# A change to a kernel

A Trainium2 kernel in Tile. Each change is traced through the code before it is run; then its result is given, and at the end why.

## The inputs

From the reference program:

~~~python
D_MODEL = 1024
BATCH = 1
SEQ = 2048
DEPTH = 1
CHUNK = 64
N_MIXERS = 2
N_POOL_LAYERS = (DEPTH + N_MIXERS - 1) // N_MIXERS
N_GLA_LAYERS = DEPTH // N_MIXERS
POOL_WIDTH = D_MODEL
POOL_WINDOWS = (2, 4, 8, 16)
POOL_GROUPS = len(POOL_WINDOWS)
POOL_GROUP_DIM = POOL_WIDTH // POOL_GROUPS
GLA_HEADS = 4
GLA_KEY_WIDTH = D_MODEL // 2
GLA_VALUE_WIDTH = D_MODEL
GLA_HEAD_K = GLA_KEY_WIDTH // GLA_HEADS
GLA_HEAD_V = GLA_VALUE_WIDTH // GLA_HEADS
GLA_GATE_RANK = 16
GLA_GATE_NORMALIZER = 16.0
GLA_IN_WIDTH = 2 * GLA_KEY_WIDTH + 2 * GLA_VALUE_WIDTH + GLA_GATE_RANK
RMS_EPS = 1e-6
GRID_W = 64
NA_W = D_MODEL // 2
NA_HEAD_DIM = 64
NA_HEADS = NA_W // NA_HEAD_DIM
NA_KH = 8
NA_KW = 16
ML_W = D_MODEL // 2
ML_HEADS = 4
ML_HEAD_DIM = ML_W // ML_HEADS
MIX_W = NA_W + ML_W
ML_CHUNK = 64
CONV_W = 5
EPS = 1e-6
IN_SPLITS = (NA_W,) * 4 + (ML_W,) * 5 + (ML_HEADS,) * 4
IN_W = 4 * NA_W + 5 * ML_W + 4 * ML_HEADS
_drawn_inputs = setup_inputs
def setup_inputs(seed=0):
    out = dict(first_inputs(seed))
    for name, value in second_inputs(seed + 1).items():
        if name != "x":
            out[name + "_2"] = value
    return out
def setup_inputs(seed=0):
    import zlib
    import numpy as np
    out = dict(_drawn_inputs(seed))
    spreads = {}
    factors = {'norm_w': 3.917,
     'pool_group_b': 5.295,
     'final_norm_w': 2.858,
     'b_ada_2': 4.042,
     'norm_w_2': 2.854,
     'conv_b_2': 64.0,
     'rpb_2': 8.0,
     'ml_norm_w_2': 3.64}
    for name, (base, spread) in spreads.items():
        noise = np.random.default_rng([zlib.crc32(name.encode()), seed]).standard_normal(out[name].shape)
        drawn = base * np.exp(spread * noise) if base else spread * noise
        out[name] = __import__('jax').numpy.asarray(drawn.astype(out[name].dtype))
    for name, factor in factors.items():
        out[name] = (out[name] * factor).astype(out[name].dtype)
    return out
~~~

## The kernel

This version passes the check below. Parts that the changes do not touch are left out, as marked.

~~~python
from contextlib import ExitStack, contextmanager
import numpy as np
import concourse.bass as bass
from concourse import mybir
F32 = mybir.dt.float32
F32R = mybir.dt.float32r
I32 = mybir.dt.int32
AF = mybir.ActivationFunctionType
ALU = mybir.AluOpType
PSUM = bass.MemoryType.PSUM
DRAM = bass.MemoryType.DRAM
T = 2048
D = 1024
HT = 1024
NEG = -1.0e30
EPS = 1e-6
EMC = 4.0 * float(np.sqrt(128.0))
V_NW, V_GB, V_PS, V_FW, V_NW2, V_FN2 = 0, 8, 16, 24, 32, 40
V_BADA = 48
V_BIN = 72
V_CW = 96
V_CB = 136
V_MLN = 144
NV = 148
C_ID, C_MF, C_MB, C_CORR = 0, 128, 256, 384
C_CM = 384 + 64
NCST = C_CM + 80
CM_COLS = ([i * 128 for i in range(8)] + [1536 + i * 128 for i in range(4)]
           + [2048 + i * 128 for i in range(8)] + [4096 + i * 128 for i in range(4)])
CMQ, CMK, CMZ, CMM, CMY = 0, 4, 8, 12, 20
KR0 = (0, 4, 12, 20)
NKR = (12, 16, 16, 12)
KC0 = (0, 8, 24, 40)
KCW = (24, 32, 32, 24)
CC = (0, 1, 1, 2)
CCW = (24, 32, 24)
def body(nc, tc, a, out):
    ctx = ExitStack()
    def pool(name, **k):
        return ctx.enter_context(tc.tile_pool(name=name, **k))
    cp = pool("const", bufs=1)
    wp = pool("wts", bufs=2)
    dp = pool("dram", bufs=1, space=DRAM)
    pacc = pool("pacc", bufs=2, space=PSUM)
    pps = pool("pps", bufs=1, space=PSUM)
    def acc():
        return pacc.tile([128, 512], F32, name="acc", tag="acc")
    @contextmanager
    def prio(base):
        old = tc.cur_priority
        tc.cur_priority = base
        yield
        tc.cur_priority = old
    def ps(tag="ps"):
        return pps.tile([128, 512], F32, name="ps", tag=tag, bufs={"ps": 3, "nst": 2, "no": 1}[tag])
    vec = cp.tile([128, NV], F32, name="vec")
    nc.sync.dma_start(vec, a["vec"])
    cst = cp.tile([128, NCST], F32, name="cst")
    nc.sync.dma_start(cst, a["cst"])
    ident = cst[:, C_ID:C_ID + 128]
    ones = cp.tile([128, 128], F32, name="ones")
    nc.vector.memset(ones, 1.0)
    def col(c, n=1):
        return vec[:, c:c + n]
    d_wp = [dp.tile([128, 8, 128], F32, name=f"d_wp{j}") for j in range(8)]
    d_h = [[dp.tile([128, HT], F32, name=f"d_h{n}_{x}") for x in range(2)] for n in range(8)]
    d_qk = [dp.tile([128, T], F32, name=f"d_qk{i}") for i in range(8)]
    d_z = [[dp.tile([128, HT], F32, name=f"d_z{i}_{x}") for x in range(2)] for i in range(8)]
    d_ml = dp.tile([8, 128, T], F32, name="d_ml")
    d_nv = dp.tile([T, 512], F32, name="d_nv")
    d_vw = [dp.tile([32, KCW[x], 512], F32, name=f"d_vw{x}") for x in range(4)]
    d_mv = dp.tile([T, 512], F32, name="d_mv")
    d_mo = dp.tile([T, 512], F32, name="d_mo")
    d_r = [dp.tile([128, T], F32, name=f"d_r{i}") for i in range(4)]
    d_rm = dp.tile([4, 128, T], F32, name="d_rm")
    d_h1 = [dp.tile([128, 512], F32, name=f"d_h1_{c}") for c in range(16)]
    d_hs = dp.tile([T, 512], F32, name="d_hs")
    d_ui = dp.tile([128, 2, 128], F32, name="d_ui")
    d_f = [dp.tile([128, HT], F32, name=f"d_f{n}") for n in range(8)]
    d_dc = dp.tile([128, 1], F32, name="d_dc")
    d_ti = [dp.tile([8, 16, 23, CCW[x]], F32, name=f"d_ti{x}") for x in range(3)]
    d_tf = [dp.tile([8, 16, 15, CCW[x]], F32, name=f"d_tf{x}") for x in range(3)]
    mod = cp.tile([128, 24], F32, name="mod")
    cs = cp.tile([128, 8], F32, name="cs")
    def split(hi, lo, src):
        nc.scalar.copy(hi, src)
        nc.vector.tensor_tensor(out=lo, in0=src, in1=hi.bitcast(F32), op=ALU.subtract)
    def load_w(src, width=128, kparts=8):
        n = kparts * width
        raw = wp.tile([128, n], F32, name="wraw", tag="wraw", bufs=1)
        nc.sync.dma_start(raw, src)
        w = wp.tile([128, 2, kparts, width], F32R, name="whl", tag="whl")
        split(w[:, 0].rearrange("p k n -> p (k n)"), w[:, 1].rearrange("p k n -> p (k n)"), raw)
        return w
    def proj_ko(w, xs):
        ps_ = [acc(), acc()]
        for k in range(8):
            for b in range(2):
                s = slice(b * 512, b * 512 + 512)
                nc.tensor.matmul(ps_[b], w[:, 0, k], xs[k][:, 0, s], start=(k == 0), stop=False)
                nc.tensor.matmul(ps_[b], w[:, 0, k], xs[k][:, 1, s], start=False, stop=False)
                nc.tensor.matmul(ps_[b], w[:, 1, k], xs[k][:, 0, s], start=False, stop=(k == 7))
        return [(ps_[b], slice(b * 512, b * 512 + 512)) for b in range(2)]
    def proj_cm(w, xs):
        for b in range(2):
            p = acc()
            s = slice(b * 512, b * 512 + 512)
            for k in range(8):
                nc.tensor.matmul(p, w[:, 0, k], xs[k][:, 0, s], start=(k == 0), stop=False)
                nc.tensor.matmul(p, w[:, 0, k], xs[k][:, 1, s], start=False, stop=False)
                nc.tensor.matmul(p, w[:, 1, k], xs[k][:, 0, s], start=False, stop=(k == 7))
            yield p, s
    def rsqrt(pool_, v, shape, tag, last=None):
        y = pool_.tile(shape, F32, name=tag + "y", tag=tag + "y")
        t = pool_.tile(shape, F32, name=tag + "t", tag=tag + "t")
        yi = y.bitcast(I32)
        nc.vector.tensor_scalar(out=yi, in0=v.bitcast(I32), scalar1=1, scalar2=None, op0=ALU.logical_shift_right)
        nc.vector.tensor_scalar(out=yi, in0=yi, scalar1=-1.0, scalar2=float(0x5F3759DF), op0=ALU.mult, op1=ALU.add)
        for it in range(3):
            nc.vector.scalar_tensor_tensor(out=t, in0=y, scalar=-0.5, in1=y, op0=ALU.mult, op1=ALU.mult)
            nc.vector.tensor_tensor(out=t, in0=t, in1=v, op=ALU.mult)
            nc.vector.scalar_tensor_tensor(out=last if (last is not None and it == 2) else y, in0=t, scalar=1.5,
                                           in1=y, op0=ALU.add, op1=ALU.mult)
        return y if last is None else last
    def token_sums(sq, n=8):
        p = acc()
        for b in range(n):
            nc.tensor.matmul(p[:, b:b + 1], sq[:, b * 128:b * 128 + 128], ones[:, 0:1], start=True, stop=True)
        return p[:, 0:n]
    def bcast(pool_, r, dst, n=8):
        for b0 in range(0, n, 4):
            p = acc()
            for b in range(b0, b0 + 4):
                dg = pool_.tile([128, 128], F32, name="dg", tag="dg")
                nc.vector.tensor_scalar(out=dg, in0=ident, scalar1=r[:, b:b + 1], scalar2=None, op0=ALU.mult)
                nc.tensor.matmul(p[:, (b - b0) * 128:(b - b0) * 128 + 128], ones, dg, start=True, stop=True)
            nc.scalar.copy(dst[:, b0 * 128:b0 * 128 + 512], p)
    def fold(g):
        u = [bigt(), bigt()]
        gw = bigt(512).rearrange("p (c n) -> p c n", c=2)
        for c in range(2):
            nc.sync.dma_start(u[c], a["uT"][g * 2 + c])
            nc.sync.dma_start(gw[:, c], a["gw"][g * 2 + c])
        st = [bigt().rearrange("p (k n) -> p k n", n=256) for _ in range(2)]
        for k2 in range(4):
            p = ps()
            for kk in range(2):
                k = k2 * 2 + kk
                for c in range(2):
                    nc.tensor.matmul(p[:, kk * 256:kk * 256 + 256], u[c][:, k * 128:k * 128 + 128], gw[:, c],
                                     start=(c == 0), stop=(c == 1))
            nc.vector.tensor_copy(st[k2 // 2][:, (k2 % 2) * 2:(k2 % 2) * 2 + 2].rearrange("p k n -> p (k n)"), p)
        for c in range(2):
            for x in range(2):
                nc.sync.dma_start(d_wp[g * 2 + c][:, 4 * x:4 * x + 4], st[x][:, :, c * 128:c * 128 + 128])
    def ada_start(ct):
        nc.sync.dma_start(ct, bass.AP(tensor=a["c"].tensor, offset=0, ap=[[0, 128], [1, D]]))
        nc.scalar.activation(out=ct, in_=ct, func=AF.Silu)
    def ada_rows(j, ct, w):
        nc.sync.dma_start(w, a["wada"][j])
        nc.vector.tensor_tensor_reduce(out=w, in0=w, in1=ct, scale=1.0, scalar=0.0, op0=ALU.mult,
                                       op1=ALU.add, accum_out=mod[:, j:j + 1])
    def ada_end():
        nc.vector.tensor_tensor(out=mod, in0=mod, in1=col(V_BADA, 24), op=ALU.add)
        nc.vector.scalar_tensor_tensor(out=cs, in0=mod[:, 8:16], scalar=1.0, in1=col(V_NW2, 8), op0=ALU.add, op1=ALU.mult)
        nc.vector.tensor_tensor(out=cs, in0=cs, in1=col(V_FW, 8), op=ALU.mult)
    def tables(x, tb):
        if True:
            W = CCW[x]
            m0 = (0, 24, 56)[x]
            tv = tb[:, 0:23 * W].rearrange("p (a b) -> p a b", b=W)
            sh = (0, -8, -8)[x]
            for h in range(8):
                nc.sync.dma_start(tv[h * 16:h * 16 + 16, 4:19],
                                  bass.AP(tensor=a["rpb"].tensor, offset=16 + sh + 465 * h, ap=[[1, 16], [31, 15], [1, W]]))
            mk = cst[:, C_CM + m0:C_CM + m0 + W]
            nc.gpsimd.tensor_tensor(out=tv[:, 4:19], in0=tv[:, 4:19],
                                    in1=mk[:, None, :].to_broadcast([128, 15, W]), op=ALU.add)
            nc.sync.dma_start(d_tf[x].rearrange("h q r c -> (h q) (r c)"), tv[:, 4:19].rearrange("p a b -> p (a b)"))
            for r0, r1 in ((0, 7), (15, 23)):
                nc.gpsimd.memset(tv[:, r0:r1], NEG)
            nc.sync.dma_start(d_ti[x].rearrange("h q r c -> (h q) (r c)"), tv.rearrange("p a b -> p (a b)"))
    ap = pool("act", bufs=8)
    big = pool("big", bufs=5)
    def act_tile(dt=F32R):
        return ap.tile([128, 2, HT], dt, name="act", tag="act")
    def bigt(n=HT):
        return big.tile([128, HT + 16], F32, name="big", tag="big")[:, 0:n]
    tc.cur_priority = 1000000
    r1c = [cp.tile([128, 8], F32, name=f"r1c{x}") for x in range(2)]
    rrc = [cp.tile([128, 8], F32, name=f"rrc{x}") for x in range(2)]
    def h2_half(hf, rrb):
        bcast(cp, rrc[hf], rrb)
        hs = []
        for k in range(8):
            h = bigt()
            nc.sync.dma_start(h, d_h[k][hf])
            nc.vector.scalar_tensor_tensor(out=h, in0=h, scalar=cs[:, k:k + 1], in1=rrb, op0=ALU.mult, op1=ALU.mult)
            x = act_tile()
            sh = mod[:, k:k + 1]
            if k % 2 == 0:
                nc.scalar.activation(out=x[:, 0], in_=h, func=AF.Identity, bias=sh)
                nc.vector.scalar_tensor_tensor(out=x[:, 1], in0=h, scalar=sh, in1=x[:, 0].bitcast(F32),
                                               op0=ALU.add, op1=ALU.subtract)
            else:
                nc.scalar.activation(out=h, in_=h, func=AF.Identity, bias=sh)
                nc.scalar.copy(x[:, 0], h)
                nc.gpsimd.tensor_tensor(out=x[:, 1], in0=h, in1=x[:, 0].bitcast(F32), op=ALU.subtract)
            hs.append(x)
        return hs
    with tc.tile_pool(name="b1y", bufs=8) as yp, tc.tile_pool(name="b1", bufs=1) as bp:
        halo = bp.tile([128, 8, 16], F32, name="halo")
        nc.vector.memset(halo, 0.0)
        for hf in range(2):
            t0 = hf * HT
            xs = []
            ssq = bp.tile([128, HT], F32, name="ssq", tag="ssq")
            for k in range(8):
                xr = bigt()
                nc.sync.dma_start(xr, a["xT"][k][:, t0:t0 + HT])
                x = act_tile()
                nc.vector.tensor_scalar(out=x[:, 0], in0=xr, scalar1=col(V_NW + k), scalar2=None, op0=ALU.mult)
                nc.vector.scalar_tensor_tensor(out=x[:, 1], in0=xr, scalar=col(V_NW + k), in1=x[:, 0].bitcast(F32),
                                               op0=ALU.mult, op1=ALU.subtract)
                if k == 0:
                    nc.scalar.activation(out=ssq, in_=xr, func=AF.Square)
                else:
                    nc.scalar.activation(out=xr, in_=xr, func=AF.Square)
                    nc.gpsimd.tensor_tensor(out=ssq, in0=ssq, in1=xr, op=ALU.add)
                xs.append(x)
            p = token_sums(ssq)
            v = bp.tile([128, 8], F32, name="v8", tag="v8")
            nc.vector.tensor_scalar(out=v, in0=p, scalar1=1.0 / D, scalar2=EPS, op0=ALU.mult, op1=ALU.add)
            r = rsqrt(bp, v, [128, 8], "rs8")
            rbc = bp.tile([128, HT], F32, name="rbc", tag="rbc")
            bcast(bp, r, rbc)
            ys = []
            if hf == 0:
                fold(0)
            for j in range(8):
                g = j // 2
                if hf == 0 and j % 2 == 1 and g < 3:
                    fold(g + 1)
                if hf == 1:
                    if j == 0:
                        ct = bp.tile([128, HT], F32, name="ct", tag="ssq")
                        ada_start(ct)
                    for jj in range(3 * j, 3 * j + 3):
                        ada_rows(jj, ct, bigt())
                elif 1 <= j <= 3:
                    tables(j - 1, bigt())
                w = load_w(a["wgate"][j])
                sg = bp.tile([128, HT], F32, name="sg", tag="sg")
                for p, s in proj_cm(w, xs):
                    nc.vector.tensor_tensor(out=sg[:, s], in0=p, in1=rbc[:, s], op=ALU.mult)
                nc.scalar.activation(out=sg, in_=sg, func=AF.Silu)
                w = load_w(d_wp[j].rearrange("p a b -> p (a b)"))
                zt = bp.tile([128, 16 + HT], F32, name="zt", tag="zt", bufs=2)
                nc.gpsimd.tensor_copy(zt[:, 0:16], halo[:, j])
                for p, s in proj_cm(w, xs):
                    nc.vector.tensor_tensor(out=zt[:, 16 + s.start:16 + s.stop], in0=p, in1=rbc[:, s], op=ALU.mult)
                if hf == 0:
                    nc.gpsimd.tensor_copy(halo[:, j], zt[:, HT:HT + 16])
                win = 2 << g
                prev = zt
                for i in range(g + 1):
                    c0 = 16 - (win - (2 << i))
                    s = bp.tile([128, 16 + HT], F32, name="wsum", tag="wsum", bufs=2)
                    sh = 1 << i
                    nc.vector.tensor_tensor(out=s[:, c0:], in0=prev[:, c0:], in1=prev[:, c0 - sh:16 + HT - sh], op=ALU.add)
                    prev = s
                if hf == 0:
                    nc.vector.tensor_tensor(out=prev[:, 16:16 + win - 1], in0=prev[:, 16:16 + win - 1],
                                            in1=cst[:, C_CORR + 16 * g:C_CORR + 16 * g + win - 1], op=ALU.mult)
                pz = bigt()
                nc.vector.scalar_tensor_tensor(out=pz, in0=prev[:, 16:], scalar=1.0 / win, in1=zt[:, 16:],
                                               op0=ALU.mult, op1=ALU.subtract)
                nc.vector.scalar_tensor_tensor(out=pz, in0=pz, scalar=col(V_GB + j), in1=sg, op0=ALU.add, op1=ALU.mult)
                y = yp.tile([128, 2, HT], F32R, name="y", tag="y")
                nc.scalar.activation(out=y[:, 0], in_=pz, func=AF.Identity, scale=col(V_PS + j))
                nc.vector.scalar_tensor_tensor(out=y[:, 1], in0=pz, scalar=col(V_PS + j), in1=y[:, 0].bitcast(F32),
                                               op0=ALU.mult, op1=ALU.subtract)
                ys.append(y)
            if hf == 1:
                ada_end()
            ss1 = bp.tile([128, HT], F32, name="ss1", tag="ss1")
            ss2 = bp.tile([128, HT], F32, name="ss2", tag="rbc")
            for n in range(8):
                xr = bp.tile([128, 16 + HT], F32, name="xr", tag="zt", bufs=2)[:, 0:HT]
                nc.sync.dma_start(xr, a["xT"][n][:, t0:t0 + HT])
                w = load_w(a["wpo"][n])
                h = bp.tile([128, 16 + HT], F32, name="h", tag="wsum", bufs=2)[:, 0:HT]
                for p, s in proj_cm(w, ys):
                    nc.vector.tensor_tensor(out=h[:, s], in0=p, in1=xr[:, s], op=ALU.add)
                nc.sync.dma_start(d_h[n][hf], h)
                for s_, sc, sq in ((ss1, 1.0, xr), (ss2, col(V_FW + n), h)):
                    if n == 0:
                        nc.scalar.activation(out=s_, in_=h, func=AF.Square, scale=sc)
                    else:
                        nc.scalar.activation(out=sq, in_=h, func=AF.Square, scale=sc)
                        nc.gpsimd.tensor_tensor(out=s_, in0=s_, in1=sq, op=ALU.add)
            p = token_sums(ss1)
            v = bp.tile([128, 8], F32, name="v8", tag="v8")
            nc.vector.tensor_scalar(out=v, in0=p, scalar1=1.0 / D, scalar2=EPS, op0=ALU.mult, op1=ALU.add)
            r1 = r1c[hf]
            rsqrt(bp, v, [128, 8], "rs8", last=r1)
            p = token_sums(ss2)
            v = bp.tile([128, 8], F32, name="v8", tag="v8")
            nc.vector.tensor_tensor(out=v, in0=r1, in1=r1, op=ALU.mult)
            nc.vector.tensor_tensor(out=v, in0=p, in1=v, op=ALU.mult)
            nc.vector.tensor_scalar(out=v, in0=v, scalar1=1.0 / D, scalar2=EPS, op0=ALU.mult, op1=ALU.add)
            r2 = rsqrt(bp, v, [128, 8], "rs8")
            nc.vector.tensor_tensor(out=rrc[hf], in0=r1, in1=r2, op=ALU.mult)
        with prio(2000000):
            hs0 = h2_half(0, bp.tile([128, HT], F32, name="rrb", tag="sg"))
    mix = ExitStack()
    one = mix.enter_context(tc.tile_pool(name="one", bufs=1))
    nap1 = mix.enter_context(tc.tile_pool(name="na", bufs=2))
    mlp = mix.enter_context(tc.tile_pool(name="ml", bufs=2))
    carry = one.tile([128, 8, 4], F32, name="carry")
    nc.vector.memset(carry, 0.0)
    gt = one.tile([128, 2, 128], F32, name="gt")
    def cm_chunk(hf, hs, i, proj=proj_cm):
        b = col(V_BIN + i)
        pr = proj(load_w(a["wcm"][i]), hs)
        t0 = hf * HT
        if i < CMZ:
            st = bigt()
            for p, s in pr:
                if i < CMK:
                    nc.vector.tensor_scalar(out=st[:, s], in0=p, scalar1=b, scalar2=0.125, op0=ALU.add, op1=ALU.mult)
                else:
                    nc.scalar.activation(out=st[:, s], in_=p, func=AF.Identity, bias=b)
            nc.sync.dma_start(d_qk[i][:, t0:t0 + HT], st)
        elif i < CMM or i >= CMY:
            j = i - CMZ if i < CMM else 4 + i - CMY
            st = bigt()
            th = bigt()
            for p, s in pr:
                nc.scalar.activation(out=st[:, s], in_=p, func=AF.Identity, bias=b)
            nc.scalar.activation(out=th, in_=st, func=AF.Tanh, scale=0.5)
            nc.vector.scalar_tensor_tensor(out=st, in0=th, scalar=1.0, in1=st, op0=ALU.add, op1=ALU.mult)
            nc.sync.dma_start(d_z[j][hf], st)
        else:
            j = i - CMM
            n = HT + 4
            u = bigt(n if hf == 0 else n + 2)
            if hf == 0:
                nc.gpsimd.memset(u[:, 0:2], 0.0)
                o, no = 2, HT - 2
            else:
                nc.gpsimd.tensor_copy(u[:, 0:4], carry[:, j])
                nc.gpsimd.memset(u[:, HT + 4:HT + 6], 0.0)
                o, no = 4, HT + 2
            for p, s in pr:
                nc.scalar.activation(out=u[:, o + s.start:o + s.stop], in_=p, func=AF.Identity, bias=b)
            if hf == 0:
                nc.gpsimd.tensor_copy(carry[:, j], u[:, HT - 2:HT + 2])
            y = bigt(no)
            nc.vector.tensor_scalar(out=y, in0=u[:, 0:no], scalar1=col(V_CW + j), scalar2=col(V_CB + j),
                                    op0=ALU.mult, op1=ALU.add)
            for t in range(1, 5):
                nc.vector.scalar_tensor_tensor(out=y, in0=u[:, t:t + no], scalar=col(V_CW + 8 * t + j), in1=y,
                                               op0=ALU.mult, op1=ALU.add)
            nc.scalar.activation(out=u[:, 0:no], in_=y, func=AF.Tanh, scale=0.5)
            nc.vector.scalar_tensor_tensor(out=y, in0=u[:, 0:no], scalar=1.0, in1=y, op0=ALU.add, op1=ALU.mult)
            t0 = 0 if hf == 0 else HT - 2
            nc.sync.dma_start(d_ml[j][:, t0:t0 + no], y)
    TMOFF = (0, 256, 512, 768, 1040, 1296)
    def tm_chunk(hf, hs, i):
        wd = 272 if i == 3 else 256
        ws = [load_w(a[f"wtm{i}"][kh], wd, 4) for kh in range(2)]
        bb = one.tile([128, 272], F32, name="btm", tag="btm", bufs=1)
# ... lines 374 to 402 left out
    def na_pair(rb, hp, nap, nb, stag):
# ... lines 404 to 408 left out
        for hh in range(2):
            kraw = nap.tile([128, 1024], F32, name="kraw", tag="naraw", bufs=nb["naraw"])
            src = d_qk[CMK + hp][hh * 64:hh * 64 + 64, kr0 * 64:kr0 * 64 + nk]
            nc.sync.dma_start(kraw[:, 0:nk], bass.AP(tensor=src.tensor, offset=src.offset, ap=[[0, 2], [T, 64], [1, nk]]))
            qraw = nap.tile([128, 1024], F32, name="qraw", tag="naraw", bufs=nb["naraw"])
            src = d_qk[hp][hh * 64:hh * 64 + 64, rb * 512:rb * 512 + 512]
            nc.sync.dma_start(qraw[:, 0:512], bass.AP(tensor=src.tensor, offset=src.offset, ap=[[0, 2], [T, 64], [1, 512]]))
            kt = nap.tile([128, 1024], F32R, name="kt", tag="kt", bufs=nb["kt"])
# ... lines 417 to 419 left out
            qt = nap.tile([128, 2, 4, 8, 16], F32R, name="qt", tag="qt", bufs=nb["qt"])
# ... lines 421 to 426 left out
        ot = nap.tile([128, 8, 64], F32, name="ot", tag="ot", bufs=1)
        for cb in range(4):
            W = KCW[cb]
# ... lines 430 to 432 left out
            vraw = nap.tile([128, 4, 128], F32, name="vraw", tag="vraw", bufs=1)
# ... lines 434 to 436 left out
            vt = nap.tile([128, 2, 4, 128], F32R, name="vt", tag="vt", bufs=nb["vt"])
# ... lines 438 to 440 left out
            for hh in range(2):
                h = 2 * hp + hh
                bt = nap.tile([128, 512], F32, name="bt", tag="bt", bufs=nb["bt"])
# ... lines 444 to 462 left out
                sm = nap.tile([128, 4], F32, name="sm", tag="sm", bufs=4)
# ... lines 464 to 470 left out
                tp = ps("nst")
                tt = nap.tile([128, 2, 4, 128], F32R, name="tt", tag="tt", bufs=nb["tt"])
# ... lines 473 to 488 left out
    cols = [one.tile([128, 128], F32, name=f"gcol{i}") for i in range(3)]
    dec = one.tile([128, 128], F32, name="dec")
    Cst = [one.tile([128, 4, 129], F32, name=f"C{dr}") for dr in range(2)]
    v1 = [one.tile([128, 4, 129], F32, name=f"v1_{dr}") for dr in range(2)]
# ... lines 493 to 495 left out
    def ml_gates():
        if True:
            room = [mlp.tile([128, HT], F32, name="mlg", tag=t, bufs=2) for t in ("mqk", "ui", "ui")]
            used = [0]
            def t_(n, w=128, p_=128):
                k, o = divmod(used[0], HT)
                if o + w > HT:
                    k, o = k + 1, 0
                used[0] = k * HT + o + w
                return room[k][0:p_, o:o + w]
# ... lines 506 to 546 left out
            def rev(ap_):
                return bass.AP(tensor=ap_.tensor, offset=ap_.offset + 127, ap=[list(ap_.ap[0]), [-1, 128]])
            def nat(dst, fn):
                fn(dst[0:64], lambda t: t[0:64])
                fn(rev(dst[64:128]), lambda t: t[64:128])
# ... lines 552 to 567 left out
    def ml_step(dr, c, i):
        t0 = c * 128
        def rid(h):
            return dr * 64 + h * 16 + i
        qk = mlp.tile([128, 8, 128], F32, name="mqk", tag="mqk", bufs=2)
# ... lines 573 to 576 left out
        ui = mlp.tile([128, 4, 2, 128], F32, name="ui", tag="ui", bufs=2)
# ... lines 578 to 591 left out
        pp = mlp.tile([128, 4, 128], F32, name="pp", tag="pp", bufs=2)
        nc.vector.tensor_tensor(out=pp, in0=s.rearrange("p (h t) -> p h t", h=4), in1=ub, op=ALU.mult)
        ks = mlp.tile([128, 4, 128], F32, name="ks", tag="ks", bufs=2)
        nc.scalar.copy(ks.rearrange("p a b -> p (a b)"), kt)
        wv = mlp.tile([128, 4, 129], F32, name="wv", tag="wv", bufs=2)
# ... lines 597 to 616 left out
        d2 = mlp.tile([128, 4], F32, name="d2", tag="d2", bufs=2)
# ... lines 618 to 624 left out
        hs = mlp.tile([128, 512], F32, name="hs", tag="hs", bufs=2)
        first = i < 8
        if not first:
            h1 = mlp.tile([128, 512], F32, name="h1", tag="h1", bufs=1)
# ... lines 629 to 638 left out
    def ml_finish(c2):
        t0 = c2 * 256
# ... lines 641 to 645 left out
        mv = one.tile([128, 8, 2], F32, name="mv", tag="mv", bufs=2)
        hv = hs.rearrange("p c (h e) -> p (c h) e", e=128)
        for x in range(8):
            stt = one.tile([128, 6], F32, name="bst", tag="bst", bufs=4)
            nc.vector.bn_stats(out=stt, in_=hv[:, x])
            nc.vector.bn_aggr(out=mv[:, x], in_=stt)
        vr = one.tile([128, 8], F32, name="vr", tag="vr", bufs=2)
# ... lines 653 to 665 left out
        ys = []
# ... lines 667 to 680 left out
    def out_half(hf, ys, fins):
        r1b = one.tile([128, HT], F32, name="r1b", tag="r1b")
        bcast(cp, r1c[hf], r1b)
        ss = one.tile([128, HT], F32, name="fss", tag="fss")
        fin = []
        for n in range(8):
            hr = one.tile([128, HT], F32, name="hr", tag="hr", bufs=3)
            nc.sync.dma_start(hr, d_h[n][hf])
            nc.vector.scalar_tensor_tensor(out=hr, in0=hr, scalar=col(V_FW + n), in1=r1b, op0=ALU.mult, op1=ALU.mult)
            f = fins[n] if fins else hr
            for p, s in proj_cm(load_w(a["wout"][n]), ys):
                nc.vector.scalar_tensor_tensor(out=f[:, s], in0=p, scalar=mod[:, 16 + n:17 + n], in1=hr[:, s],
                                               op0=ALU.mult, op1=ALU.add)
            if fins is None:
                nc.sync.dma_start(d_f[n], f)
            if n == 0:
                nc.scalar.activation(out=ss, in_=f, func=AF.Square)
            else:
                nc.scalar.activation(out=hr, in_=f, func=AF.Square)
                nc.gpsimd.tensor_tensor(out=ss, in0=ss, in1=hr, op=ALU.add)
            fin.append(f)
        p = token_sums(ss)
        v = one.tile([128, 8], F32, name="fv8", tag="fv8")
        nc.vector.tensor_scalar(out=v, in0=p, scalar1=1.0 / D, scalar2=EPS, op0=ALU.mult, op1=ALU.add)
        r = rsqrt(one, v, [128, 8], "frs")
        rb_ = one.tile([128, HT], F32, name="rb_", tag="rb_")
        bcast(cp, r, rb_)
        for n in range(8):
            f = fin[n]
            if fins is None:
                f = one.tile([128, HT], F32, name="hr", tag="hr", bufs=3)
                nc.sync.dma_start(f, d_f[n])
            nc.vector.scalar_tensor_tensor(out=f, in0=f, scalar=col(V_FN2 + n), in1=rb_, op0=ALU.mult, op1=ALU.mult)
            nc.sync.dma_start(out[n][:, hf * HT:hf * HT + HT], f)
    def p2_main(hf, hs):
        cm_chunk(hf, hs, CMM, proj_ko)
        tm_chunk(hf, hs, 3)
        tm_chunk(hf, hs, 2)
        for i in range(CMM + 1, CMY):
            cm_chunk(hf, hs, i)
        for hp in range(4):
            cm_chunk(hf, hs, CMK + hp)
            cm_chunk(hf, hs, CMQ + hp)
        tm_chunk(hf, hs, 0)
        tm_chunk(hf, hs, 1)
        for x in range(4):
            nc.gpsimd.dma_start(d_vw[x][hf * 16:hf * 16 + 16],
                                d_nv[hf * HT:hf * HT + HT].rearrange("(r c) e -> r c e", c=64)[:, KC0[x]:KC0[x] + KCW[x]])
    def p2_fill(hf, hs):
        tm_chunk(hf, hs, 4)
        tm_chunk(hf, hs, 5)
        for i in list(range(CMZ, CMM)) + list(range(CMY, CMY + 4)):
            cm_chunk(hf, hs, i, proj_ko if i == CMY + 3 else proj_cm)
    with prio(2000000):
        p2_main(0, hs0)
    with prio(6000000):
        p2_fill(0, hs0)
    with prio(3000000):
        hs1 = h2_half(1, bigt())
        p2_main(1, hs1)
    with prio(6500000):
        p2_fill(1, hs1)
    nb1 = dict(naraw=2, kt=2, qt=2, vt=2, bt=3, tt=2)
    with prio(2500000):
        for hp in range(4):
            na_pair(0, hp, nap1, nb1, "nst")
    with prio(3400000):
        ml_gates()
    with prio(3500000):
        for i in range(16):
            ml_step(0, i, i)
            ml_step(1, 15 - i, i)
            if i % 4 == 1:
                na_pair(1, i // 4, nap1, nb1, "nst")
    mix.close()
    one = pool("fone", bufs=1)
    with tc.tile_pool(name="na2", bufs=2) as nap2:
        nb2 = dict(naraw=3, kt=3, qt=3, vt=3, bt=4, tt=3)
        with prio(7000000):
            for rb in (2, 3):
                for hp in range(4):
                    na_pair(rb, hp, nap2, nb2, "ps")
    with prio(6800000):
        for c2 in (0, 1, 2, 3, 7, 6, 5, 4):
            ml_finish(c2)
    y2p = pool("y2", bufs=8)
    tc.cur_priority = 7500000
    ys = y_half(0, lambda k: act_tile())
    ys1 = y_half(1, lambda k: y2p.tile([128, 2, HT], F32R, name="y2", tag="y2"))
    with prio(7600000):
        out_half(0, ys, None)
    tc.cur_priority = 8000000
    ft = [act_tile(F32) for _ in range(4)]
    out_half(1, ys1, [ft[n // 2][:, n % 2] for n in range(8)])
    ctx.close()
def lay(inp):
    f = lambda k: np.asarray(inp[k])
    c_ = np.ascontiguousarray
    o = {}
    o["xT"] = c_(f("x")[0].T.reshape(8, 128, T))
    W = f("pool_in_w")[0]
    ch = lambda w: c_(w.reshape(8, 128, w.shape[1] // 128, 128).transpose(2, 1, 0, 3).reshape(-1, 128, 1024))
    o["uT"] = c_(W[:, :D].T.reshape(8, 128, D))
    o["gw"] = c_(f("pool_group_w")[0].reshape(8, 128, 256))
    o["wgate"] = ch(W[:, D:])
    o["wpo"] = ch(f("pool_out_w")[0])
    wi = f("w_in_2")[0]
    o["wcm"] = ch(np.concatenate([wi[:, c:c + 128] for c in CM_COLS], axis=1))
# ... lines 789 to 826 left out
def kernel(**inputs):
    import concourse.bacc as _bacc
    import concourse.tile as _tile
    from concourse.bass_utils import run_bass_kernel_spmd as _run
    nc = _bacc.Bacc("TRN2", target_bir_lowering=False, num_devices=1)
    arrays = lay(inputs)
    a = {k: nc.dram_tensor(k, v.shape, F32, kind="ExternalInput").ap() for k, v in arrays.items()}
    out = nc.dram_tensor("outT", (8, 128, T), F32, kind="ExternalOutput").ap()
    with _tile.TileContext(nc, schedule_with_timeline_sim=True) as tc:
        body(nc, tc, a, out)
    r = _run(nc, [arrays], core_ids=[0])
    return np.ascontiguousarray(np.asarray(r.results[0]["outT"]).reshape(D, T).T)[None]
~~~

## The check

Each version is built for the chip and then run in the instruction-level simulator with its race detector on. The run must end, and the outputs must be finite and agree with the reference within bounds. A version can fail by a data race, a semaphore race, a deadlock, NaN or inf, wrong values, a read of memory that it has not written, or a refusal by the build. The simulator fills memory that was never written with NaN and refuses most reads of bytes that still belong to an earlier tile. Tile gives a tile its slot at its first write; tiles of one tag take their slots in the order in which the code first writes them, while other ready work may be reordered; a deadlock over slots is found when the kernel is built.

## Change 1, to the kernel above

~~~diff
--- before.py
+++ after.py
@@ -92,8 +92,8 @@
         w = wp.tile([128, 2, kparts, width], F32R, name="whl", tag="whl")
         split(w[:, 0].rearrange("p k n -> p (k n)"), w[:, 1].rearrange("p k n -> p (k n)"), raw)
         return w
-    def proj_ko(w, xs):
-        ps_ = [acc(), acc()]
+    def proj_ko(w, xs, tag=None):
+        ps_ = [ps(tag) if tag else acc() for _ in range(2)]
         for k in range(8):
             for b in range(2):
                 s = slice(b * 512, b * 512 + 512)
@@ -101,9 +101,9 @@
                 nc.tensor.matmul(ps_[b], w[:, 0, k], xs[k][:, 1, s], start=False, stop=False)
                 nc.tensor.matmul(ps_[b], w[:, 1, k], xs[k][:, 0, s], start=False, stop=(k == 7))
         return [(ps_[b], slice(b * 512, b * 512 + 512)) for b in range(2)]
-    def proj_cm(w, xs):
+    def proj_cm(w, xs, tag=None):
         for b in range(2):
-            p = acc()
+            p = ps(tag) if tag else acc()
             s = slice(b * 512, b * 512 + 512)
             for k in range(8):
                 nc.tensor.matmul(p, w[:, 0, k], xs[k][:, 0, s], start=(k == 0), stop=False)
@@ -122,14 +122,16 @@
             nc.vector.scalar_tensor_tensor(out=last if (last is not None and it == 2) else y, in0=t, scalar=1.5,
                                            in1=y, op0=ALU.add, op1=ALU.mult)
         return y if last is None else last
-    def token_sums(sq, n=8):
-        p = acc()
+    def token_sums(*sq, n=8, tag=None):
+        p = ps(tag) if tag else acc()
         for b in range(n):
-            nc.tensor.matmul(p[:, b:b + 1], sq[:, b * 128:b * 128 + 128], ones[:, 0:1], start=True, stop=True)
+            for x, q in enumerate(sq):
+                nc.tensor.matmul(p[:, b:b + 1], q[:, b * 128:b * 128 + 128], ones[:, 0:1], start=(x == 0),
+                                 stop=(x == len(sq) - 1))
         return p[:, 0:n]
-    def bcast(pool_, r, dst, n=8):
+    def bcast(pool_, r, dst, n=8, tag=None):
         for b0 in range(0, n, 4):
-            p = acc()
+            p = ps(tag) if tag else acc()
             for b in range(b0, b0 + 4):
                 dg = pool_.tile([128, 128], F32, name="dg", tag="dg")
                 nc.vector.tensor_scalar(out=dg, in0=ident, scalar1=r[:, b:b + 1], scalar2=None, op0=ALU.mult)
@@ -190,7 +192,6 @@
     r1c = [cp.tile([128, 8], F32, name=f"r1c{x}") for x in range(2)]
     rrc = [cp.tile([128, 8], F32, name=f"rrc{x}") for x in range(2)]
     def h2_half(hf, rrb):
-        bcast(cp, rrc[hf], rrb)
         hs = []
         for k in range(8):
             h = bigt()
@@ -211,94 +212,41 @@
     with tc.tile_pool(name="b1y", bufs=8) as yp, tc.tile_pool(name="b1", bufs=1) as bp:
         halo = bp.tile([128, 8, 16], F32, name="halo")
         nc.vector.memset(halo, 0.0)
-        for hf in range(2):
-            t0 = hf * HT
+        def x_tiles(hf):
             xs = []
-            ssq = bp.tile([128, HT], F32, name="ssq", tag="ssq")
+            sums = [bp.tile([128, HT], F32, name="ssq", tag="ssq"), bp.tile([128, HT], F32, name="ssq2", tag="sg")][:2 - hf]
             for k in range(8):
-                xr = bigt()
-                nc.sync.dma_start(xr, a["xT"][k][:, t0:t0 + HT])
                 x = act_tile()
-                nc.vector.tensor_scalar(out=x[:, 0], in0=xr, scalar1=col(V_NW + k), scalar2=None, op0=ALU.mult)
+                if hf == 0:
+                    raw = yp.tile([128, 2, HT], F32, name="xraw", tag="y")
+                    xr, sq = raw[:, 0], raw[:, 1]
+                else:
+                    xr = sq = bigt()
+                nc.sync.dma_start(xr, a["xT"][k][:, hf * HT:hf * HT + HT])
+                if hf == 0 and k % 2 == 1:
+                    nc.scalar.activation(out=x[:, 0], in_=xr, func=AF.Copy, scale=col(V_NW + k))
+                else:
+                    nc.vector.tensor_scalar(out=x[:, 0], in0=xr, scalar1=col(V_NW + k), scalar2=None, op0=ALU.mult)
                 nc.vector.scalar_tensor_tensor(out=x[:, 1], in0=xr, scalar=col(V_NW + k), in1=x[:, 0].bitcast(F32),
                                                op0=ALU.mult, op1=ALU.subtract)
-                if k == 0:
+                ssq = sums[k % len(sums)]
+                if k < len(sums):
                     nc.scalar.activation(out=ssq, in_=xr, func=AF.Square)
                 else:
-                    nc.scalar.activation(out=xr, in_=xr, func=AF.Square)
-                    nc.gpsimd.tensor_tensor(out=ssq, in0=ssq, in1=xr, op=ALU.add)
+                    nc.scalar.activation(out=sq, in_=xr, func=AF.Square)
+                    eng = nc.vector if k % len(sums) == 1 else nc.gpsimd
+                    eng.tensor_tensor(out=ssq, in0=ssq, in1=sq, op=ALU.add)
                 xs.append(x)
-            p = token_sums(ssq)
+            return xs, sums
+        def x_norm(sums, tag=None):
+            p = token_sums(*sums, tag=tag)
             v = bp.tile([128, 8], F32, name="v8", tag="v8")
             nc.vector.tensor_scalar(out=v, in0=p, scalar1=1.0 / D, scalar2=EPS, op0=ALU.mult, op1=ALU.add)
             r = rsqrt(bp, v, [128, 8], "rs8")
             rbc = bp.tile([128, HT], F32, name="rbc", tag="rbc")
-            bcast(bp, r, rbc)
-            ys = []
-            if hf == 0:
-                fold(0)
-            for j in range(8):
-                g = j // 2
-                if hf == 0 and j % 2 == 1 and g < 3:
-                    fold(g + 1)
-                if hf == 1:
-                    if j == 0:
-                        ct = bp.tile([128, HT], F32, name="ct", tag="ssq")
-                        ada_start(ct)
-                    for jj in range(3 * j, 3 * j + 3):
-                        ada_rows(jj, ct, bigt())
-                elif 1 <= j <= 3:
-                    tables(j - 1, bigt())
-                w = load_w(a["wgate"][j])
-                sg = bp.tile([128, HT], F32, name="sg", tag="sg")
-                for p, s in proj_cm(w, xs):
-                    nc.vector.tensor_tensor(out=sg[:, s], in0=p, in1=rbc[:, s], op=ALU.mult)
-                nc.scalar.activation(out=sg, in_=sg, func=AF.Silu)
-                w = load_w(d_wp[j].rearrange("p a b -> p (a b)"))
-                zt = bp.tile([128, 16 + HT], F32, name="zt", tag="zt", bufs=2)
-                nc.gpsimd.tensor_copy(zt[:, 0:16], halo[:, j])
-                for p, s in proj_cm(w, xs):
-                    nc.vector.tensor_tensor(out=zt[:, 16 + s.start:16 + s.stop], in0=p, in1=rbc[:, s], op=ALU.mult)
-                if hf == 0:
-                    nc.gpsimd.tensor_copy(halo[:, j], zt[:, HT:HT + 16])
-                win = 2 << g
-                prev = zt
-                for i in range(g + 1):
-                    c0 = 16 - (win - (2 << i))
-                    s = bp.tile([128, 16 + HT], F32, name="wsum", tag="wsum", bufs=2)
-                    sh = 1 << i
-                    nc.vector.tensor_tensor(out=s[:, c0:], in0=prev[:, c0:], in1=prev[:, c0 - sh:16 + HT - sh], op=ALU.add)
-                    prev = s
-                if hf == 0:
-                    nc.vector.tensor_tensor(out=prev[:, 16:16 + win - 1], in0=prev[:, 16:16 + win - 1],
-                                            in1=cst[:, C_CORR + 16 * g:C_CORR + 16 * g + win - 1], op=ALU.mult)
-                pz = bigt()
-                nc.vector.scalar_tensor_tensor(out=pz, in0=prev[:, 16:], scalar=1.0 / win, in1=zt[:, 16:],
-                                               op0=ALU.mult, op1=ALU.subtract)
-                nc.vector.scalar_tensor_tensor(out=pz, in0=pz, scalar=col(V_GB + j), in1=sg, op0=ALU.add, op1=ALU.mult)
-                y = yp.tile([128, 2, HT], F32R, name="y", tag="y")
-                nc.scalar.activation(out=y[:, 0], in_=pz, func=AF.Identity, scale=col(V_PS + j))
-                nc.vector.scalar_tensor_tensor(out=y[:, 1], in0=pz, scalar=col(V_PS + j), in1=y[:, 0].bitcast(F32),
-                                               op0=ALU.mult, op1=ALU.subtract)
-                ys.append(y)
-            if hf == 1:
-                ada_end()
-            ss1 = bp.tile([128, HT], F32, name="ss1", tag="ss1")
-            ss2 = bp.tile([128, HT], F32, name="ss2", tag="rbc")
-            for n in range(8):
-                xr = bp.tile([128, 16 + HT], F32, name="xr", tag="zt", bufs=2)[:, 0:HT]
-                nc.sync.dma_start(xr, a["xT"][n][:, t0:t0 + HT])
-                w = load_w(a["wpo"][n])
-                h = bp.tile([128, 16 + HT], F32, name="h", tag="wsum", bufs=2)[:, 0:HT]
-                for p, s in proj_cm(w, ys):
-                    nc.vector.tensor_tensor(out=h[:, s], in0=p, in1=xr[:, s], op=ALU.add)
-                nc.sync.dma_start(d_h[n][hf], h)
-                for s_, sc, sq in ((ss1, 1.0, xr), (ss2, col(V_FW + n), h)):
-                    if n == 0:
-                        nc.scalar.activation(out=s_, in_=h, func=AF.Square, scale=sc)
-                    else:
-                        nc.scalar.activation(out=sq, in_=h, func=AF.Square, scale=sc)
-                        nc.gpsimd.tensor_tensor(out=s_, in0=s_, in1=sq, op=ALU.add)
+            bcast(bp, r, rbc, tag=tag)
+            return rbc
+        def h_norm(hf, ss1, ss2):
             p = token_sums(ss1)
             v = bp.tile([128, 8], F32, name="v8", tag="v8")
             nc.vector.tensor_scalar(out=v, in0=p, scalar1=1.0 / D, scalar2=EPS, op0=ALU.mult, op1=ALU.add)
@@ -311,8 +259,100 @@
             nc.vector.tensor_scalar(out=v, in0=v, scalar1=1.0 / D, scalar2=EPS, op0=ALU.mult, op1=ALU.add)
             r2 = rsqrt(bp, v, [128, 8], "rs8")
             nc.vector.tensor_tensor(out=rrc[hf], in0=r1, in1=r2, op=ALU.mult)
+        def gate(hf, j, xs, rbc, pr=None):
+            sg = bp.tile([128, HT], F32, name="sg", tag="sg" if hf == 1 or j % 2 == 0 else "ssq")
+            for p, s in pr or proj_cm(load_w(a["wgate"][j]), xs):
+                nc.vector.tensor_tensor(out=sg[:, s], in0=p, in1=rbc[:, s], op=ALU.mult)
+            nc.scalar.activation(out=sg, in_=sg, func=AF.Silu)
+            return sg
+        def pooled(hf, j, xs, rbc, sg):
+            g = j // 2
+            w = load_w(d_wp[j].rearrange("p a b -> p (a b)"))
+            zt = bp.tile([128, 16 + HT], F32, name="zt", tag="zt", bufs=2)
+            nc.gpsimd.tensor_copy(zt[:, 0:16], halo[:, j])
+            for p, s in proj_cm(w, xs):
+                nc.vector.tensor_tensor(out=zt[:, 16 + s.start:16 + s.stop], in0=p, in1=rbc[:, s], op=ALU.mult)
+            if hf == 0:
+                nc.gpsimd.tensor_copy(halo[:, j], zt[:, HT:HT + 16])
+            win = 2 << g
+            prev = zt
+            for i in range(g + 1):
+                c0 = 16 - (win - (2 << i))
+                s = bp.tile([128, 16 + HT], F32, name="wsum", tag="wsum", bufs=2)
+                sh = 1 << i
+                nc.vector.tensor_tensor(out=s[:, c0:], in0=prev[:, c0:], in1=prev[:, c0 - sh:16 + HT - sh], op=ALU.add)
+                prev = s
+            if hf == 0:
+                nc.vector.tensor_tensor(out=prev[:, 16:16 + win - 1], in0=prev[:, 16:16 + win - 1],
+                                        in1=cst[:, C_CORR + 16 * g:C_CORR + 16 * g + win - 1], op=ALU.mult)
+            pz = bigt()
+            nc.vector.scalar_tensor_tensor(out=pz, in0=prev[:, 16:], scalar=1.0 / win, in1=zt[:, 16:],
+                                           op0=ALU.mult, op1=ALU.subtract)
+            nc.vector.scalar_tensor_tensor(out=pz, in0=pz, scalar=col(V_GB + j), in1=sg, op0=ALU.add, op1=ALU.mult)
+            y = yp.tile([128, 2, HT], F32R, name="y", tag="y")
+            nc.scalar.activation(out=y[:, 0], in_=pz, func=AF.Identity, scale=col(V_PS + j))
+            nc.vector.scalar_tensor_tensor(out=y[:, 1], in0=pz, scalar=col(V_PS + j), in1=y[:, 0].bitcast(F32),
+                                           op0=ALU.mult, op1=ALU.subtract)
+            return y
+        def h_chunk(hf, n, ys, ss1, ss2):
+            xr = bp.tile([128, 16 + HT], F32, name="xr", tag="zt", bufs=2)[:, 0:HT]
+            nc.sync.dma_start(xr, a["xT"][n][:, hf * HT:hf * HT + HT])
+            w = load_w(a["wpo"][n])
+            h = bp.tile([128, 16 + HT], F32, name="h", tag="wsum", bufs=2)[:, 0:HT]
+            for p, s in proj_cm(w, ys):
+                nc.vector.tensor_tensor(out=h[:, s], in0=p, in1=xr[:, s], op=ALU.add)
+            nc.sync.dma_start(d_h[n][hf], h)
+            for s_, sc, sq in ((ss1, 1.0, xr), (ss2, col(V_FW + n), h)):
+                if n == 0:
+                    nc.scalar.activation(out=s_, in_=h, func=AF.Square, scale=sc)
+                else:
+                    nc.scalar.activation(out=sq, in_=h, func=AF.Square, scale=sc)
+                    nc.gpsimd.tensor_tensor(out=s_, in0=s_, in1=sq, op=ALU.add)
+        w0 = load_w(a["wgate"][0])
+        xs, sums = x_tiles(0)
+        pr0 = proj_ko(w0, xs, "nst")
+        fold(0)
+        pr1 = list(proj_cm(load_w(a["wgate"][1]), xs))
+        rbc = x_norm(sums, "ps")
+        sgs = [gate(0, 0, xs, rbc, pr0), gate(0, 1, xs, rbc, pr1)]
+        ys = []
+        for j in range(8):
+            if j % 2 == 0 and j < 6:
+                fold(j // 2 + 1)
+            if j % 2 == 1 and j < 6:
+                tables(j // 2, bigt())
+            ys.append(pooled(0, j, xs, rbc, sgs[j]))
+            if j < 6:
+                sgs.append(gate(0, j + 2, xs, rbc))
+        ss1 = bp.tile([128, HT], F32, name="ss1", tag="ss1")
+        ss2 = bp.tile([128, HT], F32, name="ss2", tag="sg")
+        for n in range(8):
+            h_chunk(0, n, ys, ss1, ss2)
+            if n == 0:
+                xs, sums = x_tiles(1)
+            if n == 5:
+                rbc = x_norm(sums)
+        ys = []
+        for j in range(8):
+            if j == 0:
+                ct = bp.tile([128, HT], F32, name="ct", tag="ssq")
+                ada_start(ct)
+            for jj in range(3 * j, 3 * j + 3):
+                ada_rows(jj, ct, bigt())
+            sg = gate(1, j, xs, rbc)
+            if j == 0:
+                h_norm(0, ss1, ss2)
+            ys.append(pooled(1, j, xs, rbc, sg))
+        ada_end()
+        rrb = bp.tile([128, HT], F32, name="rrb", tag="sg")
+        bcast(cp, rrc[0], rrb)
+        ss1 = bp.tile([128, HT], F32, name="ss1", tag="ss1")
+        ss2 = bp.tile([128, HT], F32, name="ss2", tag="rbc")
+        for n in range(8):
+            h_chunk(1, n, ys, ss1, ss2)
+        h_norm(1, ss1, ss2)
         with prio(2000000):
-            hs0 = h2_half(0, bp.tile([128, HT], F32, name="rrb", tag="sg"))
+            hs0 = h2_half(0, rrb)
     mix = ExitStack()
     one = mix.enter_context(tc.tile_pool(name="one", bufs=1))
     nap1 = mix.enter_context(tc.tile_pool(name="na", bufs=2))
@@ -736,7 +776,9 @@
     with prio(6000000):
         p2_fill(0, hs0)
     with prio(3000000):
-        hs1 = h2_half(1, bigt())
+        rrb = bigt()
+        bcast(cp, rrc[1], rrb)
+        hs1 = h2_half(1, rrb)
         p2_main(1, hs1)
     with prio(6500000):
         p2_fill(1, hs1)
~~~

### Trace

1. The hunks, in order.
   - `proj_ko`, `proj_cm`, `token_sums` and `bcast` gain `tag=None`, which chooses `ps(tag)` (PSUM tags `ps` 3, `nst` 2) or `acc()` (2 banks). `token_sums` now sums several inputs.
   - `h2_half` loses its `bcast`.
   - The loop over `hf` becomes `x_tiles`, `x_norm`, `h_norm`, `gate`, `pooled` and `h_chunk`. They use pool `b1` (bufs=1: `ssq`, `sg`, `rbc`, `ss1`, `v8`, `rs8y`, `rs8t`, `dg`; bufs=2: `zt`, `wsum`), pool `b1y` tag `y` (8), `big` (5), `act` (8) and `whl` (2).
   - A new driver interleaves the halves, moving `h_norm(0, ...)` behind `gate(1, 0, ...)`.
   - The caller of `h2_half(1, ...)` now does its own `bcast` into a `bigt()`.

2. PSUM helpers. For column b, `token_sums` issues `start=(x == 0)` then `stop=(x == len(sq) - 1)`. With two inputs, the matmuls for b=0 are start, then accumulate, and only afterwards does b=1 start. The Trainium skill (PSUM) says a first matmul clears the bits of the whole 2 KiB bank but no data. Does b=1's start harm b=0? Column 0 is complete by then, and column 1's second matmul finds its own bit set. The sums are right. The banks total 2 + 3 + 2 + 1 = 8.

3. `x_tiles(0)`. `sums` holds A (tag `ssq`) and B (tag `sg`). Trip k=0: `raw` takes a `y` slot, DMA fills `raw[:, 0]`, Vector writes `x[:, 0]`, and Square writes A. Trip k=1: the Activation engine writes `x[:, 0]` with `AF.Copy, scale=col(V_NW + k)`, and Square writes B. Trip k=4: Square goes into `raw[:, 1]` and GpSimd adds it into A. Trip k=7: Vector adds into B. Every byte read is written first. The Copy takes a `[128,1]` scale, and ScalarE's affine accepts per-partition pointers; its bias stays the default. Eight raws fill eight `y` slots of equal byte size, and all their readers come before the first `y`.

4. Start of half 0. `pr0 = proj_ko(w0, xs, "nst")` holds both `nst` banks. `fold(0)` takes five `big` slots and `ps` banks. `pr1 = list(proj_cm(...))` holds both `acc` banks. Does `x_norm(sums, "ps")` need an `acc`? Both its `token_sums` and its `bcast` receive `tag="ps"`, so they rotate over the three `ps` banks. A and B are then read for the last time. `gate(0, 0, ..., pr0)` takes tag `sg` after B, and `gate(0, 1, ..., pr1)` takes `ssq` after A and drains `acc`. `pr or proj_cm(...)` short-circuits on a nonempty list. This part moves forward.

5. Loop of half 0. Trip j=0: `fold(1)`, then `pooled(0, 0)` reads `sgs[0]`, then `gate(0, 2)` takes `sg`. The last reader of the old `sg` comes before the new first write. Trip j=3: `tables(1)`, `pooled(0, 3)` reads `sgs[3]` (`ssq`), then `gate(0, 5)` takes `ssq`. Trip j=7: only `pooled(0, 7)`. Folds 1, 2 and 3 run at j=0, 2 and 4, ahead of the reads of `d_wp[2]`, `d_wp[4]` and `d_wp[6]`. `fold` uses five big tiles and `pz` is a later one; none of the five waits on `pz`. Tables 0, 1 and 2 run at j=1, 3 and 5, as needed.

6. `h_chunk(0, n)`. `ss1` takes tag `ss1`, and `ss2` takes tag `sg`, freed after `pooled(0, 6)`. At n=0, `x_tiles(1)` creates `ssq` (free after `pooled(0, 7)`) and a `sg`-tagged tile cut off by `[:2 - hf]`. That second tile is never written, so by the first-write rule it claims no slot. The act slots are free once the gates and `pooled(0, 7)` have read them. At n=5, `x_norm(sums)` takes `acc` and `rbc`. The old `rbc` is finished after `pooled(0, 7)`, and `ss2` no longer uses that tag. At n=7, `ss2` gets its last add. Its remaining reader is `token_sums(ss2)` in `h_norm(0, ss1, ss2)`.

7. Start of half 1. `ct` takes `ssq`, which `x_norm` has finished with, and three `ada_rows` use `big`. Next come `sg = gate(1, 0, xs, rbc)` and only afterwards `if j == 0: h_norm(0, ss1, ss2)`. In `gate` with hf=1 the tag is `"sg" if hf == 1 or ...`, hence `sg`, which has one slot in `b1`. Who holds it? `ss2` of half 0, until `h_norm(0, ...)` has read it.

8. Can `h_norm` go ahead of the gate's first write of `sg`, since other ready work may be reordered? The `acc` tiles in code order are:
   - X: gate, b=0, written by 24 matmuls, read by `tensor_tensor(out=sg[:, 0:512], in0=p, ...)`.
   - Y: gate, b=1, read by the write to `sg[:, 512:1024]`.
   - Z: `token_sums(ss1)` in `h_norm`, called without a tag, so `acc()`.
   - Z2: `token_sums(ss2)`, likewise `acc()`.

   `pacc` has bufs=2 and earlier `acc` tiles drain into `h`. X takes one slot and Y the other. X can be released only after Vector has written `sg[:, 0:512]`, and Y only after `sg[:, 512:1024]`. Those writes need the `sg` slot, freed only when Z2's matmuls have read `ss2`. Z2 comes after Z, and Z needs X or Y released.

9. Is there a way out? Z cannot take the second slot ahead of Y, since tiles of one tag are first written in code order. Even then X would stay held, and the one slot left would serve Z and Z2 only in that forbidden order. Do the `ps` or `nst` banks help? `gate(1, ...)` calls `proj_cm(load_w(...), xs)` and `h_norm` calls `token_sums(ss1)`, both with `tag=None`, so neither does. The removed code ran both `token_sums` before any gate of the next half and kept `ss2` on tag `rbc`. The cycle is therefore new: `sg` write → release of `ss2` → Z2 → Z → release of X or Y → `sg` write. Every edge is a slot or data dependency, independent of priority or timing.

10. The other places. After `gate(1, 0)`, `rrb` takes `sg` after `pooled(1, 7)` has read the last sg, and `bcast(cp, rrc[0], rrb)` reads `rrc[0]` written by `h_norm(0)`. The second `ss2` uses `rbc` after its last read in `pooled(1, 7)`, and `h_norm(1)` precedes `h2_half`. For half 1, `rrb = bigt()` is one big tile read through all eight k, leaving four slots for `h`, the same occupancy as a `bigt()` passed as argument. New SBUF tags: none. The lines left out (`tm_chunk`, `na_pair`, the ml functions, `y_half`) do not touch tags `sg` or `acc` inside the cycle, since they are traced later.

11. Weighing. The cycle of steps 8 and 9 holds on every schedule and is met while the build assigns slots, before any value is computed. The unwritten `sg`-tagged tile of step 6 is only a slight doubt, and no other fault was found. The forecast is a slot deadlock found at build, around `gate(1, 0, ...)` and `h_norm(0, ss1, ss2)`.

Verdict before the run: it deadlocks (chance of passing: 4 in 100).

### Result

The version deadlocked.

~~~text
DeadlockException: Deadlock detected!
Tile zt_2571 (needed by I-2572, InstTensorCopy from kernel.py::272) is waiting for a slot of tag 'zt' (without tag= or offset=, a tile's tag is its name) of pool 'b1' (bufs=2); all of that tag's slots are held by zt_2301, zt_2436.
Tile sg_2186 (needed by I-2217, InstTensorTensor from kernel.py::265) is waiting for a slot of tag 'sg' (without tag= or offset=, a tile's tag is its name) of pool 'b1' (bufs=1); all of that tag's slots are held by ss2_1545.
Tile acc_2245 (needed by I-2246, InstMatmult from kernel.py::129) is waiting for a slot of tag 'acc' (without tag= or offset=, a tile's tag is its name) of pool 'pacc' (bufs=2); all of that tag's slots are held by acc_2192, acc_2218.
Tile wraw_2508 (needed by I-2509, InstDMACopy from kernel.py::91) is waiting for a slot of tag 'wraw' (without tag= or offset=, a tile's tag is its name) of pool 'wts' (bufs=1); all of that tag's slots are held by wraw_2431.
Tile whl_2433 (needed by I-2434, InstTensorCopy from kernel.py::86) is waiting for a slot of tag 'whl' (without tag= or offset=, a tile's tag is its name) of pool 'wts' (bufs=2); all of that tag's slots are held by whl_2298, whl_2375.
If the tiles on a line above must be live at the same time, raise bufs= for their tag or give some of them another tag.
  line 877, in kernel: with _tile.TileContext(nc, schedule_with_timeline_sim=True) as tc:
~~~

## Trying a fix

Steps 8 and 9 found it: `sg_2186` waits on `ss2_1545`, while `acc_2245` is Z, shut out by X and Y, `acc_2192` and `acc_2218`. A repair must give `h_norm` banks outside `acc`; tag `ps` does, and leaves the first gate in front.

~~~diff
--- before.py
+++ after.py
@@ -248,10 +248,10 @@
             return rbc
         def h_norm(hf, ss1, ss2):
-            p = token_sums(ss1)
+            p = token_sums(ss1, tag="ps")
             v = bp.tile([128, 8], F32, name="v8", tag="v8")
             nc.vector.tensor_scalar(out=v, in0=p, scalar1=1.0 / D, scalar2=EPS, op0=ALU.mult, op1=ALU.add)
             r1 = r1c[hf]
             rsqrt(bp, v, [128, 8], "rs8", last=r1)
-            p = token_sums(ss2)
+            p = token_sums(ss2, tag="ps")
             v = bp.tile([128, 8], F32, name="v8", tag="v8")
             nc.vector.tensor_tensor(out=v, in0=r1, in1=r1, op=ALU.mult)
~~~

Both sums now rotate over the three `ps` banks, whose earlier users, the folds and the first `x_norm`, need nothing from half 1. So `ss2` is read and `sg` freed while the gate still holds both `acc` banks. No tile or bank is added. The risk is a second fault behind the first, in half 1 or at `rrb`; the walk through their slots shows no further cycle. Chance of passing: 88 in 100.

The patched version passed the check.

The run confirms that with both sums on tag `ps` the version builds and passes the check; it was not run on a chip. The patch cures the fault and gives up nothing of the change; it moves both sums from the first-write order of tag `acc` to that of tag `ps`. Later users of `ps` stand partly in left-out lines, so for them only the run speaks. Neither edit was run alone. By the code the one on `ss2` is needed, since Z2 in `acc` would still wait for X or Y; the one on `ss1` is not, since Z in `acc` could wait until Z2 has freed `sg` and the gate has drained. "A repair must give `h_norm` banks outside `acc`" is too strong: by the code, calling `h_norm(0, ss1, ss2)` before `gate` also breaks the cycle, though not run here.

## Why change 1 failed

The deciding rule is the check's own statement that tiles of one tag are first written in code order. A blocked tile therefore blocks every later tile of its tag, and priority cannot reorder around it. The `zt`, `wraw` and `whl` lines of the message are later projection and load work piled up behind the cycle.

On a chip. The build stops while the instructions are being ordered, so no program exists and nothing reaches a chip.

The trace in hindsight. The verdict before the run was right. Steps 7 to 9 decided it, and they hold. Step 5's "none of the five waits on `pz`" is true only of the `pz` of the same or a later trip: the tiles of folds 2 and 3 come after the `pz` tiles of earlier trips in tag `big` and can wait for their slots, which makes no cycle. Recounted: 24 matmuls per `acc` tile of a gate, eight PSUM banks, five `big` tiles per `fold`.

The patched version keeps the other points judged in steps 2, 3 and 6: the shared-bank start flags, the Copy with a column scale, the `y`-tagged raws and the `sg`-tagged tile that is never written. Its pass settles them as far as the check goes. Step 10 judged the left-out functions without their lines, resting on their later place in the code.

To carry over. When a change moves a new tile's first write, in code order, ahead of the last reader of an old tile whose slot it must take, check which slots, in PSUM or SBUF, that reader and the tiles it waits for need, and whether any of these can be freed only after the blocked write.
